# A change to a kernel

A Trainium2 kernel in raw Bass. Each change is traced through the code before it is run; then its result is given, and at the end why.

## The inputs

From the reference program:

~~~python
D_MODEL = 1024
BATCH = 1
SEQ = 1024
DEPTH = 1
HEAD_DIM = 64
GDN_HEADS = 6
GDN_DIM = GDN_HEADS * HEAD_DIM
GDN_CONV = 4
GDN_CHUNK = 64
NSA_HEADS = 6
NSA_KV_HEADS = 2
NSA_GROUP = NSA_HEADS // NSA_KV_HEADS
NSA_DIM = NSA_HEADS * HEAD_DIM
NSA_KV_DIM = NSA_KV_HEADS * HEAD_DIM
CMP_STRIDE = 16
CMP_LEN = 2 * CMP_STRIDE
SEL_BLOCK = 64
SEL_TOPK = 8
WINDOW = 512
Q_BLOCK = 128
CONV_CH = 256
CONV_WIDTH = 31
MIX_DIM = GDN_DIM + NSA_DIM + CONV_CH
D_FF = 2816
FFN_CONV = 3
ROPE_THETA = 10000.0
EPS = 1e-6
NEG = -1e30
FORCE = 1e4
SPLIT_SIZES = (GDN_DIM, GDN_DIM, GDN_DIM, GDN_DIM, GDN_HEADS, GDN_HEADS,
               NSA_DIM, NSA_KV_DIM, NSA_KV_DIM, NSA_KV_DIM, NSA_KV_DIM, NSA_KV_DIM, NSA_KV_DIM,
               3 * NSA_HEADS, 2 * CONV_CH)
IN_DIM = sum(SPLIT_SIZES)
kernel_name = "hybrid_gdn_nsa_conformer_block"
_drawn_inputs = setup_inputs
def setup_inputs(seed: int = 0) -> dict:
    key = jax.random.key(seed)
    ks = jax.random.split(key, 26)
    f32 = jnp.float32
    nrm = lambda k, shape, sc: jax.random.normal(k, shape, f32) * sc
    gain = lambda k, n: 1.0 + 0.05 * jax.random.normal(k, (DEPTH, n), f32)
    dt = jnp.exp(jax.random.uniform(ks[10], (DEPTH, GDN_HEADS), f32, math.log(1e-3), math.log(1e-1)))
    return {
        "x": jax.random.normal(ks[0], (BATCH, SEQ, D_MODEL), f32),
        "positions": (jnp.arange(SEQ, dtype=jnp.int32)[None, :]
                      + jax.random.randint(ks[1], (BATCH, 1), 0, SEQ, dtype=jnp.int32)),
        "norm_mix_pre": gain(ks[2], D_MODEL),
        "norm_mix_post": gain(ks[3], D_MODEL),
        "norm_ffn_pre": gain(ks[4], D_MODEL),
        "norm_ffn_post": gain(ks[5], D_MODEL),
        "w_in": nrm(ks[6], (DEPTH, D_MODEL, IN_DIM), D_MODEL ** -0.5),
        "w_out": nrm(ks[7], (DEPTH, MIX_DIM, D_MODEL), MIX_DIM ** -0.5),
        "gdn_conv_w": nrm(ks[8], (DEPTH, GDN_CONV, 3 * GDN_DIM), GDN_CONV ** -0.5),
        "gdn_a_log": jnp.log(jax.random.uniform(ks[9], (DEPTH, GDN_HEADS), f32, 1.0, 16.0)),
        "gdn_dt_bias": dt + jnp.log(-jnp.expm1(-dt)),
        "gdn_norm_g": gain(ks[11], HEAD_DIM),
        "nsa_cmp_wk": nrm(ks[12], (DEPTH, CMP_LEN, HEAD_DIM, HEAD_DIM), (CMP_LEN * HEAD_DIM) ** -0.5),
        "nsa_cmp_wv": nrm(ks[13], (DEPTH, CMP_LEN, HEAD_DIM, HEAD_DIM), (CMP_LEN * HEAD_DIM) ** -0.5),
        "nsa_cmp_pe_k": nrm(ks[14], (DEPTH, CMP_LEN, HEAD_DIM), 0.02),
        "nsa_cmp_pe_v": nrm(ks[15], (DEPTH, CMP_LEN, HEAD_DIM), 0.02),
        "cc_dw_w": nrm(ks[16], (DEPTH, CONV_WIDTH, CONV_CH), CONV_WIDTH ** -0.5),
        "cc_dw_b": nrm(ks[17], (DEPTH, CONV_CH), 0.02),
        "cc_ln_g": gain(ks[18], CONV_CH),
        "cc_ln_b": nrm(ks[19], (DEPTH, CONV_CH), 0.02),
        "ffn_w_up": nrm(ks[20], (DEPTH, D_MODEL, 2 * D_FF), D_MODEL ** -0.5),
        "ffn_conv_w": nrm(ks[21], (DEPTH, FFN_CONV, 2 * D_FF), FFN_CONV ** -0.5),
        "ffn_w_down": nrm(ks[22], (DEPTH, D_FF, D_MODEL), D_FF ** -0.5),
    }
def setup_inputs(seed=0):
    import zlib
    import numpy as np
    out = dict(_drawn_inputs(seed))
    spreads = {}
    factors = {'nsa_cmp_pe_k': 22.322, 'nsa_cmp_pe_v': 4.584, 'cc_dw_b': 3.027, 'cc_ln_b': 5.28}
    for name, (base, spread) in spreads.items():
        noise = np.random.default_rng([zlib.crc32(name.encode()), seed]).standard_normal(out[name].shape)
        drawn = base * np.exp(spread * noise) if base else spread * noise
        out[name] = __import__('jax').numpy.asarray(drawn.astype(out[name].dtype))
    for name, factor in factors.items():
        out[name] = (out[name] * factor).astype(out[name].dtype)
    return out
~~~

## The kernel

This version passes the check below. Parts that the changes do not touch are left out, as marked.

~~~python
import math
from contextlib import ExitStack
import numpy as np
import concourse.bass as bass
from concourse import mybir
F32 = mybir.dt.float32
BF16 = mybir.dt.bfloat16
I32 = mybir.dt.int32
ACT = mybir.ActivationFunctionType
ALU = mybir.AluOpType
AX = mybir.AxisListType
P = 128
S = 1024
D = 1024
NT = S // P
KD = D // P
HD = 64
GH = 6
GDIM = GH * HD
CH = 64
NH = 6
KV = 2
GRP = NH // KV
STRIDE = 16
CLEN = 32
NCMP = S // STRIDE - 1
# ... lines 27 to 41 left out
CM_BLOCKS = [(C_CU, 512), (C_GQ, 384), (C_GK, 384), (C_GV, 384), (C_NKC, 256)]
TM_BLOCKS = [(C_GZ, GDIM + 2 * GH), (C_NKS, 512), (C_NQ, NH * HD + 3 * NH)]
# ... lines 44 to 47 left out
    def view(self, at, shape, dtype=F32):
        words = int(np.prod(shape)) * (1 if dtype in (F32, I32) else 2) // (1 if dtype in (F32, I32) else 4)
        v = self.arena[:, at:at + words]
        if dtype != F32:
            v = v.bitcast(dtype)
        if len(shape) > 1:
            names = " ".join(f"d{i}" for i in range(len(shape)))
            v = v.rearrange(f"p ({names}) -> p {names}", **{f"d{i}": n for i, n in enumerate(shape)})
        return v
def bc(ap, dim, n):
    v = ap.unsqueeze(dim)
    shape = list(v.shape)
    shape[dim] = n
    return v.broadcast_to(shape)
class Count:
    def __init__(self, sem):
        self.sem, self.n = sem, 0
    def up(self, ins):
        ins.then_inc(self.sem, 1)
        self.n += 1
        return ins
    def settle(self, eng):
        eng.wait_ge(self.sem, self.n)
# ... lines 71 to 76 left out
BLOCKS = CM_BLOCKS + TM_BLOCKS
NCM = len(CM_BLOCKS)
# ... lines 79 to 82 left out
LEVELS = 6
# ... lines 84 to 217 left out
def build(nc, a, out, scratch):
    ctx = ExitStack()
    with ctx:
        sem_names = {}
        def sem(name):
            if name not in sem_names:
                sem_names[name] = ctx.enter_context(nc.semaphore(name))
            return sem_names[name]
# ... lines 226 to 229 left out
        R = Regions(arena)
        psum = ctx.enter_context(nc.psum_tensor("psum", [P, 8, 512], F32))
        hT_hi = R.view(0, [KD, S], BF16)
        hT_lo = R.view(4096, [KD, S], BF16)
        wst = [R.view(8192 + 1024 * c, [2, 512]) for c in range(4)]
        wb_hi = [R.view(12288 + 4096 * s, [KD, 512], BF16) for s in range(2)]
        wb_lo = [R.view(12288 + 4096 * s + 2048, [KD, 512], BF16) for s in range(2)]
# ... lines 237 to 251 left out
        at = [50272]
# ... lines 253 to 295 left out
        Ic = small([CH])
# ... lines 297 to 310 left out
        m1 = [8192]
        def mix1(shape, dtype=F32):
            w = int(np.prod(shape)) // (2 if dtype == BF16 else 1)
            v_ = R.view(m1[0], shape, dtype)
            m1[0] += w
            assert m1[0] <= 20480, m1
            return v_
        m2 = [40032]
        def mix2(shape, dtype=F32):
            w = int(np.prod(shape)) // (2 if dtype == BF16 else 1)
            v_ = R.view(m2[0], shape, dtype)
            m2[0] += w
            assert m2[0] <= 50272, m2
            return v_
        Umask = mix1([CH])
        SL = mix1([P])
        strict = mix1([CH])
        Ucum = mix1([P])
        half_ones = [mix1([P]) for _ in range(2)]
        blk_of = mix1([S], BF16)
        cmask = mix1([NT, CH], BF16)
        nm = mix1([LEVELS, CH])
        assert m1[0] <= 10240
        ctok = R.view(44128, [NT, CCH])
        cact = R.view(46176, [2, S])
# ... lines 336 to 355 stand in the diff
        mtmp = sq2.rearrange("p h d -> p (h d)").rearrange("p (h c) -> p h c", h=3)
        vcbd = mix1([3, P])
        kdec = [mix2([GH, HD]) for _ in range(2)]
# ... lines 359 to 365 stand in the diff
        oacc = mix2([NH, HD])
        otmp = mix2([NH, HD])
        mtmp_n = otmp.rearrange("p h d -> p (h d)").rearrange("p (h c) -> p h c", h=3)
        csc = mix2([NH, CH])
        cmpg = mix2([NSLC, NSLC])
        cmpe = mix2([NSLC, NSLC])
# ... lines 372 to 436 left out
        def conf_act(act):
# ... lines 438 to 445 left out
            act.activation(mix_hi[:, 6:8, :], cact, ACT.Copy).then_inc(sem("cc_hi"), 1)
        nsa_pt = [s for s in MIX if s[0] in ("Nq", "Nc2", "Nidx", "NT", "No")]
        def pt_use(step):
            return nsa_pt.index(step)
        nsa_slot = [s for s in nsa_pt if s[0] in ("Nc2", "NT")]
        def pts(step):
# ... lines 452 to 460 stand in the diff
            sp.dma_start(alog, a["gdn_a_log"][0].partition_broadcast(P)).then_inc(sem("gp_in"), 16)
            sp.wait_ge(sem("wc_zero"), 2)
            for w, dst, name in (("nsa_cmp_wk", wck, "wck_in"), ("nsa_cmp_wv", wcv, "wcv_in")):
                if dst is wcv:
                    sp.wait_ge(sem("wc_zero"), 4)
                for kv in range(KV):
                    r = slice(HD * kv, HD * kv + HD)
                    sp.dma_start(dst[r, :, HD * kv:HD * kv + HD], a[w][0].rearrange("l d e -> d l e")).then_inc(sem(name), 16)
# ... lines 469 to 472 left out
        def mixer_constants(pool, own, part):
# ... lines 474 to 478 left out
            if part == 0:
                pool.wait_ge(sem("w_hi"), 4 * len(BLOCKS))
                pool.wait_ge(sem("w_lo"), 4 * len(BLOCKS))
# ... lines 482 to 539 left out
        def mixer_pool(pool):
# ... lines 541 to 545 left out
            pool.tensor_tensor(mix_lo[:, 6:8, :], cact, mix_hi[:, 6:8, :], ALU.subtract).then_inc(sem("cc_lo"), 1)
# ... lines 547 to 552 left out
            o = kc[0:NCMP].rearrange("p (h e d) -> p h e d", h=2, e=2)
            c_ = vn.rearrange("p h d -> p (h d)")[0:NCMP, 0:P].rearrange("p (h e d) -> p h e d", h=2, e=2)
# ... lines 555 to 562 stand in the diff
                pool.wait_ge(sem("g_n"), 2 * t + 2)
                scaled(kb, kn, beta, t).then_inc(sem("g_kq"), 1)
                scaled(qg, qn, EG, t).then_inc(sem("g_kq"), 1)
                pool.wait_ge(sem("g_kq"), 2 * t + 2)
                scaled(kbg, kb, EG, t).then_inc(sem("g_kk2"), 1)
# ... lines 568 to 570 left out
            def A3a(t):
                if t:
                    pool.wait_ge(sem("g_uwm"), 2 * t)
# ... lines 574 to 587 stand in the diff
            def C2(t):
                pool.wait_ge(sem("c_hi"), t + 1)
                tok = slice(t * P, (t + 1) * P)
                pool.tensor_tensor(mix_lo[:, 0:3, tok], mtmp, mix_hi[:, 0:3, tok], ALU.subtract).then_inc(sem("m_lo"), 1)
            def Nc1(t):
                if t == 0:
                    pool.wait_ge(sem("n_pcn"), 1)
                    pool.affine_select(out=csc, in_=csc, compare_op=ALU.is_ge, fill=0.0, base=-(CLEN - 1),
# ... lines 596 to 599 left out
            def Nc3(t):
                add(t, 0)
            def Ne(t, kind):
                if kind == 0:
                    add(t, 1)
            def No(t):
                pool.wait_ge(sem("n_hi"), t + 1)
                tok = slice(t * P, (t + 1) * P)
                pool.tensor_tensor(mix_lo[:, 3:6, tok], mtmp_n, mix_hi[:, 3:6, tok], ALU.subtract).then_inc(sem("mn_lo"), 1)
# ... lines 609 to 615 stand in the diff
                    steps[step[0]](*step[1:])
        def mixer_act(act):
            flat = lambda x: x.rearrange("p h d -> p (h d)")
# ... lines 619 to 625 left out
            act.activation(stat_c, zab[:, :, GDIM + GH:], ACT.Exp, scale=-1.0).then_inc(sem("gp_e"), 1)
# ... lines 627 to 630 left out
            for c in range(2):
                for par, rows in enumerate((LO, HI)):
                    src = psum[rows, 4, 128 + 64 * c:176 + 64 * c].rearrange("p (t h e) -> p t h e", t=NT, e=2)[:, :, :, par]
                    act.activation(EGL[rows, :, c, :], src, ACT.Exp).then_inc(sem("gp_exp"), 1)
# ... lines 635 to 637 left out
            for p, kv in ((0, 0), (1, 0), (2, 1)):
                act.activation(vcbd[0:NCMP, p, 0:HD], vc[:, HD * kv:HD * kv + HD], ACT.Copy).then_inc(sem("vc_out"), 1)
# ... lines 640 to 650 stand in the diff
                act.wait_ge(sem("g_ss"), t + 1)
                act.activation(rs, ss, ACT.Ln, bias=eps_c).then_inc(sem("g_ln"), 1)
                act.wait_ge(sem("g_ln"), t + 1)
                act.activation(rs, rs, ACT.Exp, scale=-0.5).then_inc(sem("g_rs"), 1)
            def A2a(t):
                act.wait_ge(sem("g_t1"), 2 * t + 2)
# ... lines 657 to 665 stand in the diff
            def X(t, l):
                act.wait_ge(sem("g_Xm"), 4 * t + l)
                act.activation(flat(Xc), psum[:, 1, 0:GDIM], ACT.Copy).then_inc(sem("g_X"), 1)
            def XT(t, l):
                act.wait_ge(sem("g_Tm"), LEVELS * t + l + 1)
                act.activation(flat(Tc), psum[:, 0, 0:GDIM], ACT.Copy).then_inc(sem("g_Tc"), 1)
            def A4(t):
                act.wait_ge(sem("g_uwm"), 2 * t + 1)
                act.activation(flat(uu[t % 2]), psum[:, 0, 0:GDIM], ACT.Copy).then_inc(sem("g_uw"), 1)
                act.wait_ge(sem("g_uwm"), 2 * t + 2)
                act.activation(flat(nwT[t % 2]), psum[:, 1, 0:GDIM], ACT.Copy, scale=-1.0).then_inc(sem("g_uw"), 1)
            def C1(t):
                act.wait_ge(sem("b_o"), t + 1)
                if t:
                    act.wait_ge(sem("m_lo"), t)
                act.activation(flat(sq2), psum[:, 3, 0:GDIM], ACT.Square).then_inc(sem("c_sq"), 1)
# ... lines 682 to 686 left out
            def C2(t):
                act.wait_ge(sem("c_tp"), t + 1)
                tok = slice(t * P, (t + 1) * P)
                act.activation(flat(mtmp), psum[:, 2, 0:GDIM], ACT.Copy, scale=gng).then_inc(sem("c_m"), 1)
                act.wait_ge(sem("c_m"), t + 1)
                act.activation(mix_hi[:, 0:3, tok], mtmp, ACT.Copy).then_inc(sem("c_hi"), 1)
            def Nq(t):
                act.wait_ge(sem("n_ptm"), pt_use(("Nq", t)) + 1)
                ps = psum[:, 6, 0:GDIM].rearrange("p (g c) -> p g c", g=GRP)
                act.activation(qpad[LO, 0], ps[LO], ACT.Copy).then_inc(sem("n_q"), 1)
                act.activation(qpad[HI, 1], ps[HI], ACT.Copy).then_inc(sem("n_pt"), 1)
            def Nc1(t):
# ... lines 699 to 718 left out
                act.activation(pts(("NT", t, kind, h, n))[:, 0:(b1 - b0) * P], psum[:, 6, 0:(b1 - b0) * P], ACT.Copy).then_inc(sem("n_pt"), 1)
            def No(t):
# ... lines 721 to 725 left out
            def WO(c):
                act.wait_ge(*late(f"wo_st{c % 4}", 16 * (c // 4 + 1)))
                act.activation(wo_hi[:, c], wo_st[c % 4], ACT.Copy).then_inc(late("wo_hi")[0], 1)
            run(dict(WO=WO, A1a=A1a, A1s=A1s, A2a=A2a, A2b=A2b, A3a=A3a, X=X, XT=XT, A4=A4, C1=C1, C1s=C1s, C2=C2, Nq=Nq, Nc1=Nc1, Nc2=Nc2,
                     Nidx=Nidx, Ns=Ns, NT=NT_, No=No))
        def mixer_dve(v):
            flat = lambda x: x.rearrange("p h d -> p (h d)")
            own = Count(sem("dve_own2"))
            def then(ins):
                own.up(ins)
                own.settle(v)
# ... lines 737 to 745 left out
            v.scalar_tensor_tensor(out=g3, in0=g3, scalar=-1.0, in1=bc(alog, 1, NT), op0=ALU.mult, op1=ALU.mult).then_inc(sem("graw"), 1)
            then(v.tensor_scalar(stat_c, stat_c, 1.0, None, ALU.add))
            then(v.reciprocal(beta.rearrange("p (t h) -> p t h", h=GH), stat_c))
            then(v.tensor_scalar(gate, gate, 1.0, None, ALU.add))
            then(v.reciprocal(gate, gate))
            v.wait_ge(sem("kc_mm"), 1)
            ps = psum[0:NCMP, 6, 0:P].rearrange("p (c d) -> p c d", d=32)
            for tab, dst in ((cos_t, vn), (sin_t, on)):
# ... lines 754 to 762 stand in the diff
            def A1n(t):
                v.wait_ge(sem("g_rs"), t + 1)
                v.scalar_tensor_tensor(out=qn, in0=psum[:, 0, 0:GDIM].rearrange("p (h d) -> p h d", h=GH), scalar=HD ** -0.5,
                                       in1=bc(rs[:, 0:GH], 2, HD), op0=ALU.mult, op1=ALU.mult).then_inc(sem("g_n"), 1)
                v.tensor_tensor(kn, psum[:, 1, 0:GDIM].rearrange("p (h d) -> p h d", h=GH), bc(rs[:, GH:], 2, HD), ALU.mult)\
                    .then_inc(sem("g_n"), 1)
            def A1b(t):
                v.wait_ge(sem("g_v"), t + 1)
                v.tensor_tensor(vb, psum[:, 0, 0:GDIM].rearrange("p (h d) -> p h d", h=GH),
# ... lines 772 to 808 stand in the diff
                v.wait_ge(sem("b_vm"), n + 1)
                v.tensor_tensor(flat(vn)[rows], psum[rows, 2, 0:GDIM], flat(uu[t % 2])[rows], ALU.add).then_inc(sem("b_vn"), 1)
                v.wait_ge(sem("b_o1"), n + 1)
                then(v.tensor_tensor(Sbd, Sbd, bc(EGL[:, t, c], 2, P), ALU.mult))
            def B2(t, c):
                n = 2 * t + c
                v.wait_ge(sem("b_dm"), n + 1)
                ps = psum[:, 2, 0:GDIM].rearrange("p (h c) -> p h c", h=3)
                for rows in (LO, HI):
                    v.tensor_tensor(Sbd[rows, :, rows], Sbd[rows, :, rows], ps[rows, :, rows], ALU.add).then_inc(sem("b_S"), 1)
            def C1r(t):
                v.wait_ge(sem("c_sq"), t + 1)
                v.tensor_reduce(ss2, sq2, AX.X, ALU.add).then_inc(sem("c_ss"), 1)
            def C1n(t):
                v.wait_ge(sem("c_rs"), t + 1)
                v.tensor_tensor(on, psum[:, 3, 0:GDIM].rearrange("p (h d) -> p h d", h=GH), bc(rs2, 2, HD), ALU.mult).then_inc(sem("c_on"), 1)
            gates = gate.rearrange("p t (h k) -> p t h k", k=3)
            heads = lambda ap: ap.rearrange("p (h d) -> p h d", h=NH)
            def Nc1(t):
                v.wait_ge(sem("n_cm"), t + 1)
                ps = heads(psum[:, 4, 0:GDIM])
# ... lines 830 to 832 left out
                v.tensor_tensor(csc, ps, bc(cmx, 2, CH), ALU.subtract).then_inc(sem("n_csc"), 1)
            def Nc1b(t):
# ... lines 835 to 838 left out
            def Nc3(t):
# ... lines 840 to 873 left out
            def Ne(t, kind):
                v.wait_ge(sem("n_exp"), s_use(t, kind, NH - 1) + 1)
                then(v.reciprocal(coef, psums[:, NH * kind:NH * kind + NH]))
                then(v.tensor_tensor(coef, coef, gates[:, t, :, 1 + kind], ALU.mult))
                v.wait_ge(sem("n_om"), 3 * t + (1 if kind else 3))
                o = heads(psum[:, 7, 0:GDIM])
                if kind:
                    if t:
                        v.wait_ge(sem("n_ptm"), pt_use(("No", t - 1)) + 1)
                    v.tensor_tensor(oacc, o, bc(coef, 2, HD), ALU.mult).then_inc(sem("n_oc"), 1)
# ... lines 884 to 890 stand in the diff
            pe.wait_ge(sem("cc_tok"), NT)
            for cat, w, bank, name, out_ in ((kcat, wck, 6, "wck_in", "kc_mm"), (vcat, wcv, 7, "wcv_in", "vc_mm")):
                pe.wait_ge(sem(name), 32)
                for l in range(CLEN):
                    lhs = cat[:, l // STRIDE, l:l + STRIDE * (NCMP - 1) + 1:STRIDE]
                    ins = pe.matmul(psum[0:NCMP, bank, 0:P], lhs, w[:, l], start=(l == 0), stop=(l == CLEN - 1))
# ... lines 897 to 911 left out
            flat = lambda x: x.rearrange("p h d -> p (h d)")
# ... lines 913 to 920 left out
            def A1b(t):
                pe.wait_ge(sem("g_n"), 2 * t + 2)
                tok = slice(t * P, (t + 1) * P)
# ... lines 924 to 926 left out
            def A2a(t):
                blocks(1, flat(kn), "g_t1")
                pe.wait_ge(sem("g_vb"), t + 1)
                pe.wait_ge(sem("g_kq"), 2 * t + 2)
                blocks(0, flat(kb), "g_t1")
# ... lines 932 to 993 stand in the diff
                pe.wait_ge(sem("g_uw"), 2 * t + 2)
                if n:
# ... lines 996 to 998 left out
                for p in range(3):
                    ins = pe.matmul(psum[rows, 2, p * P:(p + 1) * P], nwT[t % 2][:, p, rows], Sbd[:, p], start=True, stop=True)
# ... lines 1001 to 1003 left out
                for p in range(3):
                    ins = pe.matmul(psum[rows, 3, p * P:(p + 1) * P], qgT[t % 2][:, p, rows], Sbd[:, p], start=(p == 0), stop=True,
                                    skip_group_check=True)
                ins.then_inc(sem("b_o1"), 1)
            def B2(t, c):
                rows = (LO, HI)[c]
                pe.wait_ge(sem("b_vn"), 2 * t + c + 1)
                for p in range(3):
                    ins = pe.matmul(psum[:, 2, p * P:(p + 1) * P], flat(kdec[t % 2])[rows, p * P:(p + 1) * P],
# ... lines 1013 to 1023 stand in the diff
                blocks(2, flat(on), "c_tp")
            def pt_free(step):
# ... lines 1026 to 1033 left out
            def Nc1(t):
# ... lines 1035 to 1059 left out
            def Nc3(t):
# ... lines 1061 to 1072 left out
            def Ns(t, kind, h):
# ... lines 1074 to 1082 left out
                for c0 in range(k0, k1, 4):
                    c1 = min(c0 + 4, k1)
                    bank = 4 + (c0 - k0) // 4
# ... lines 1086 to 1090 left out
                    if sel:
                        ins = pe.matmul(o, selT[0:NSLC, kv], blk_of[0:NSLC, c0 * P:c1 * P], start=False, stop=True,
                                    skip_group_check=True)
# ... lines 1094 to 1098 left out
            def NT_(t, kind, h, n):
# ... lines 1100 to 1103 left out
                k0, _ = key_blocks(t, kind)
# ... lines 1105 to 1108 left out
            def NV(t, kind, h, n):
# ... lines 1110 to 1116 left out
                for b in range(b0, b1):
                    ins = pe.matmul(psum[:, 7, h * HD:(h + 1) * HD], pts(("NT", t, kind, h, n))[:, (b - b0) * P:(b - b0 + 1) * P],
                                    vsw[:, b, kind, kv * HD:kv * HD + HD], start=(h == 0 and b == k0), stop=True,
                                    skip_group_check=True)
                if h == NH - 1 and b1 == k1:
                    ins.then_inc(sem("n_om"), 1)
            def No(t):
# ... lines 1124 to 1128 left out
            run(dict(A1a=A1a, A1b=A1b, A2a=A2a, A2b=A2b, A3a=A3a, A3b=A3b, M=M, X=X, XT=XT, A4=A4, B1=B1, B2=B2, B3=B3,
                     C2=C2, Nq=Nq, Nc1=Nc1, Nc2=Nc2, Nc3=Nc3, Nidx=Nidx, Ns=Ns, NT=NT_, NV=NV, No=No))
# ... lines 1131 to 1308 left out
        def up_dve(v):
            taps = pcol[:, PC_FCONV:PC_FCONV + 6 * NF].rearrange("p (l j) -> p l j", j=NF)
            def body(i, first):
                for s in range(2):
# ... lines 1313 to 1318 left out
                    for g in range(2):
                        ps = up_ps[s][:, g]
# ... lines 1321 to 1423 left out
        def down_pe(pe):
# ... lines 1425 to 1441 left out
            for m in range(2):
# ... lines 1443 to 1445 left out
                    for s in range(2):
                        step(2 * i + s, s, m, "")
                if m == 0:
# ... lines 1449 to 1454 stand in the diff
        def silu(act, c):
            act.wait_ge(sem("conv_done"), c + 1)
            act.activation(qkvT[:, c], qkvT[:, c], ACT.Silu).then_inc(sem("qkv_ready"), 1)
        def kt_copy(act, t):
            act.wait_ge(sem("kT_done"), t + 1)
            act.activation(kT2[:, :, t * P:(t + 1) * P],
                           tp_ps[t % 2][:, 0:256].rearrange("p (w c) -> p w c", w=2), ACT.Copy).then_inc(sem("kT_out"), 1)
        def h_gain(v, t):
# ... lines 1463 to 1465 left out
            ps = cm_ps[t % 2].rearrange("p (k c) -> p k c", k=KD)
            v.tensor_tensor(x_hg[t % 2], ps, bc(pcol[:, PC_GMIX:PC_GMIX + KD], 2, P), ALU.mult).then_inc(sem("h_gained"), 1)
# ... lines 1468 to 1477 left out
        def _(sp):
# ... lines 1479 to 1491 left out
            for half in range(2):
                c = slice(HD * half, HD * half + HD)
                sp.dma_start(prow[PC_GNG:PC_GNG + 1, 0, c], a["gdn_norm_g"]).then_inc(sem("prow_in"), 16)
                sp.dma_start(prow[4:4 + CLEN, 2, c], a["nsa_cmp_pe_k"][0]).then_inc(sem("prow_in"), 16)
                sp.dma_start(prow[36:36 + CLEN, 2, c], a["nsa_cmp_pe_v"][0]).then_inc(sem("prow_in"), 16)
# ... lines 1497 to 1499 left out
            sp.dma_start(pos_i[0:NCMP, NT:NT + 1],
                         a["positions"][0, CLEN - 1:S].rearrange("(n o) -> n o", o=1)[0:(NCMP - 1) * STRIDE + 1:STRIDE, :],
# ... lines 1502 to 1513 stand in the diff
                        sp.dma_start(wst[c][:, :, 0:384], wv[c][:, :, col:col + 384]).then_inc(sem(f"w_st{c}"), 16)
                        sp.dma_start(wst[c][:, :, 384:402], wv[c][:, :, C_NG:C_NG + 18]).then_inc(sem("w_gate"), 16)
                    elif (col, n) == TM_BLOCKS[1]:
                        sp.dma_start(wst[c][:, :, 0:n], wv[c][:, :, col:col + n]).then_inc(sem(f"w_st{c}"), 16)
                    else:
                        sp.dma_start(wst[c][:, :, 0:n], wv[c][:, :, col:col + n]).then_inc(sem(f"w_st{c}"), 16)
# ... lines 1520 to 1524 left out
        def _(pool):
            own = Count(sem("pool_own"))
            own_consts = Count(sem("pool_own2"))
            pool.memset(prow, 0.0).then_inc(sem("prow_zeroed"), 1)
            pool.memset(pos_i, 0).then_inc(sem("pos_zeroed"), 1)
            own.up(pool.memset(eps_c, EPS))
            own.up(pool.memset(ident, 0.0))
            own.up(pool.memset(identb, 0.0))
            own.settle(pool)
# ... lines 1534 to 1536 left out
            for t in range(NT):
                pool.wait_ge(sem("h_hi"), t + 1)
# ... lines 1539 to 1550 stand in the diff
                    for t in range(NT):
                        s = t % 2
# ... lines 1553 to 1558 left out
                        pool.tensor_tensor(o[:, :, :, 0, :], vc[:, :, :, 0, :], vs[:, :, :, 1, :], ALU.subtract).then_inc(sem("rot"), 1)
# ... lines 1560 to 1562 left out
                if b == NCM + 2:
                    for t in range(NT):
# ... lines 1565 to 1574 left out
                        pool.tensor_tensor(o[:, :, :, 0, :], vc[:, :, :, 0, :], vs[:, :, :, 1, :], ALU.subtract).then_inc(sem("rot"), 1)
# ... lines 1576 to 1583 left out
        def _(act):
            act.wait_ge(sem("pool_own"), 3)
            for t in range(NT):
                act.wait_ge(sem(f"x_in{t % 4}"), 16 * (t // 4 + 1))
                act.activation(psum[:, 4:6, :].rearrange("p a b -> p (a b)"), x_in[t % 4], ACT.Square,
# ... lines 1589 to 1610 stand in the diff
            act.wait_ge(sem("rope_arg"), 2)
            act.activation(cos_t, turns, ACT.Sin).then_inc(sem("rope_tab"), 1)
            i = 0
            for b in range(NCM):
                for _, j in [x for x in CM_ORDER if x[0] == b]:
                    ps = cm_ps[i % 2]
                    act.wait_ge(sem("cm_done"), i + 1)
                    if b == 0:
                        if j < 2:
                            act.activation(cacc[:, j], ps, ACT.Copy).then_inc(sem("cu_out"), 1)
                        else:
                            act.wait_ge(sem("pcol_ready"), 3)
                            act.wait_ge(sem("rope_tab"), 2)
                            act.activation(glu[:, j - 2], ps, ACT.Tanh, scale=0.5).then_inc(sem("cu_out"), 1)
# ... lines 1625 to 1635 left out
            for b in range(3):
                for t in range(NT):
                    n = b * NT + t
                    act.wait_ge(sem("tm_done"), n + 1)
                    ps = tm_ps[n % 2]
# ... lines 1641 to 1659 left out
        def _(v):
# ... lines 1661 to 1684 left out
            for t in range(NT):
                v.wait_ge(sem("rms"), t + 1)
                own.up(v.reciprocal(rstd[:, t:t + 1], rms[:, t:t + 1]))
                own.settle(v)
# ... lines 1689 to 1691 left out
                if t == 0:
                    v.wait_ge(sem("pcol_tp"), 3)
                    for j in range(3):
                        v.tensor_copy(pcol[:, j * P:(j + 1) * P], psum[:, 6, j * P:(j + 1) * P]).then_inc(sem("pcol_ready"), 1)
                    v.wait_ge(sem("pcol_ready"), 3)
# ... lines 1697 to 1703 stand in the diff
            def cc_taps(c, s0, s1):
                for s in range(s0, s1):
                    col = PC_CCW + 2 * (CW - 1 - s) + c
                    w = pcol[:, col:col + 1]
                    if s == 0:
                        own.up(v.tensor_scalar(cacc[:, c], glu[:, c], w, pcol[:, PC_CCB + c:PC_CCB + c + 1], ALU.mult, ALU.add))
                    else:
                        own.settle(v)
# ... lines 1712 to 1714 left out
            for b in range(NCM):
                for _, j in [x for x in CM_ORDER if x[0] == b]:
                    ps = cm_ps[i % 2]
# ... lines 1718 to 1734 left out
                    elif b == 4:
                        v.wait_ge(sem("cm_done"), i + 1)
                        dst = (kcat, vcat)[j]
# ... lines 1738 to 1750 left out
            for b in (1, 2):
                for t in range(NT):
                    n = b * NT + t
                    ps = tm_ps[n % 2]
# ... lines 1755 to 1781 left out
        def _(pe):
# ... lines 1783 to 1803 left out
            for b in range(NCM):
                pe.wait_ge(sem("w_lo"), 4 * b + 4)
                for _, j in [x for x in CM_ORDER if x[0] == b]:
# ... lines 1807 to 1816 left out
                    ps = cm_ps[i % 2]
# ... lines 1818 to 1825 left out
            for b in range(3):
                B = NCM + b
                n_cols = BLOCKS[B][1]
                pe.wait_ge(sem("w_lo"), 4 * B + 4)
                for t in range(NT):
# ... lines 1831 to 1837 left out
                    ps = tm_ps[n % 2][:, 0:n_cols]
# ... lines 1839 to 1874 left out
~~~

## The check

Each version is built for the chip and then run in the instruction-level simulator with its race detector on. The run must end, and the outputs must be finite and agree with the reference within bounds. A version can fail by a data race, a semaphore race, a deadlock, NaN or inf, wrong values, a read of memory that it has not written, or a refusal by the build. The simulator fills memory that was never written with NaN and refuses most reads of bytes that still belong to an earlier tile.

## Change 1, to the kernel above

~~~diff
--- before.py
+++ after.py
@@ -336,20 +336,17 @@
         mix_hi = R.view(0, [KD, S], BF16)
         mix_lo = R.view(4096, [KD, S], BF16)
         qn, kn, kb, kbg, qg, vb = [mix1([GH, HD]) for _ in range(6)]
-        MIbd = mix1([GH, P])
         kTn = mix1([3, P])
-        kbTp = mix1([3, 2, P])
-        qTp = mix1([3, 2, P])
+        kbT = mix1([3, P])
+        qT = mix1([3, P])
         Drhs = mix1([GH, CH])
         DTc = mix1([GH, CH])
         DTs = mix1([GH, CH])
         LTc = mix1([GH, CH])
-        sq = R.view(m1[0] - GH * CH, [2 * GH, HD])
-        QTc = mix1([GH, CH])
-        LTbd = mix1([GH, P])
-        Tbd = mix1([GH, P])
+        sq = mix1([2 * GH, HD])
         Xc, Tc, MIc = Drhs, qg, kb
         Sbd = mix1([3, P])
+        m1[0] = 14336 + CLEN * P
         vn = mix1([GH, HD])
         on = mix1([GH, HD])
         sq2 = mix1([GH, HD])
@@ -359,7 +356,7 @@
         qgT = [mix2([3, P]) for _ in range(2)]
         uu = [mix2([GH, HD]) for _ in range(2)]
         nwT = [mix2([3, P]) for _ in range(2)]
-        QTbd = [mix2([GH, P]) for _ in range(2)]
+        QTc = [mix2([GH, CH]) for _ in range(2)]
         qpad = mix2([KV, GRP, P])
         Pb = [mix2([S]) for _ in range(2)]
         PTs = [mix2([512]) for _ in range(2)]
@@ -452,9 +449,6 @@
             return PTs[nsa_slot.index(step) % 2]
         def s_use(t, kind, h):
             return 2 * NH * t + NH * (1 - kind) + h
-        def bd(dst, src, rows):
-            c = slice(rows.start, rows.stop)
-            return dst[rows, :, c], src[rows]
         LO, HI = slice(0, CH), slice(CH, P)
         def mixer_loads(sp):
             sp.dma_start(dtb, a["gdn_dt_bias"][0].partition_broadcast(P)).then_inc(sem("gp_in"), 16)
@@ -555,8 +549,7 @@
             s_ = on.rearrange("p h d -> p (h d)")[0:NCMP, 0:P].rearrange("p (h e d) -> p h e d", h=2, e=2)
             pool.tensor_tensor(o[:, :, 0, :], c_[:, :, 0, :], s_[:, :, 1, :], ALU.subtract).then_inc(sem("kc_rot"), 1)
             pool.tensor_tensor(o[:, :, 1, :], s_[:, :, 0, :], c_[:, :, 1, :], ALU.add).then_inc(sem("kc_rot"), 1)
-            for m in (qpad, qTp, QTbd[0], QTbd[1]):
-                pool.memset(m, 0.0).then_inc(sem("mix_zero"), 1)
+            pool.memset(qpad, 0.0).then_inc(sem("mix_zero"), 1)
             def scaled(dst, src, by, t):
                 return pool.tensor_tensor(dst, src, bc(by[:, GH * t:GH * t + GH], 2, HD), ALU.mult)
             def A1b(t):
@@ -574,14 +567,6 @@
                 pool.tensor_tensor(Drhs, bc(Umask, 1, GH), bc(graw[:, GH * t:GH * t + GH], 2, CH), ALU.mult).then_inc(sem("g_drhs"), 1)
                 pool.wait_ge(sem("g_DT"), t + 1)
                 pool.tensor_tensor(DTs, DTc, bc(strict, 1, GH), ALU.mult).then_inc(sem("g_DTs"), 1)
-            def A3b(t):
-                pool.wait_ge(sem("g_QTc"), t + 1)
-                if t >= 2:
-                    pool.wait_ge(sem("b_o"), t - 1)
-                for rows in (LO, HI):
-                    d_, s_ = bd(QTbd[t % 2], QTc, rows)
-                    pool.tensor_copy(d_, s_).then_inc(sem("g_QT"), 1)
-                pool.wait_ge(sem("g_QT"), 2 * t + 2)
             def C1(t):
                 pool.wait_ge(sem("c_on"), t + 1)
                 pool.tensor_tensor(on, on, zab[:, t, 0:GDIM].rearrange("p (h d) -> p h d", h=GH), ALU.mult).then_inc(sem("c_og"), 1)
@@ -609,7 +594,7 @@
             def WO(c):
                 pool.wait_ge(*late("wo_hi", c + 1))
                 pool.tensor_tensor(wo_lo[:, c], wo_st[c % 4], wo_hi[:, c], ALU.subtract).then_inc(late("wo_lo")[0], 1)
-            run(dict(WO=WO, A1b=A1b, A3a=A3a, A3b=A3b, C1n=C1, C2=C2, Nc1b=Nc1, Nc3=Nc3, Ne=Ne, No=No))
+            run(dict(WO=WO, A1b=A1b, A3a=A3a, C1n=C1, C2=C2, Nc1b=Nc1, Nc3=Nc3, Ne=Ne, No=No))
         def run(steps):
             for step in MIX:
                 if step[0] in steps:
@@ -640,11 +625,9 @@
             act.activation(flat(qn)[0:NCMP, P:2 * P], vc, ACT.Copy).then_inc(sem("vc_out"), 1)
             act.wait_ge(sem("kcT_mm"), 1)
             act.activation(kcT, psum[:, 2, 0:CH], ACT.Copy).then_inc(sem("kcT_out"), 1)
-            act.wait_ge(sem("mix_zero"), 4)
+            act.wait_ge(sem("mix_zero"), 1)
             def A1a(t):
                 act.wait_ge(sem("g_qk"), t + 1)
-                if t:
-                    act.wait_ge(sem("g_QT"), 2 * t)
                 for i in range(2):
                     act.activation(flat(sq)[:, GDIM * i:GDIM * i + GDIM], psum[:, i, 0:GDIM], ACT.Square).then_inc(sem("g_sq"), 1)
             def A1s(t):
@@ -657,9 +640,7 @@
                 act.activation(kTn, psum[:, 1, 0:GDIM].rearrange("p (h c) -> p h c", h=3), ACT.Copy).then_inc(sem("g_kT"), 1)
             def A2b(t):
                 act.wait_ge(sem("g_t2"), 2 * t + 2)
-                ps = psum[:, 1, 0:GDIM].rearrange("p (h c) -> p h c", h=3)
-                for par, rows in enumerate((LO, HI)):
-                    act.activation(qTp[rows, :, par, :], ps[rows], ACT.Copy).then_inc(sem("g_qT"), 1)
+                act.activation(flat(qT), psum[:, 1, 0:GDIM], ACT.Copy).then_inc(sem("g_qT"), 1)
             def A3a(t):
                 act.wait_ge(sem("g_D"), t + 1)
                 act.activation(flat(DTc), psum[:, 0, 0:GDIM], ACT.Exp).then_inc(sem("g_DT"), 1)
@@ -754,9 +735,7 @@
                 v.tensor_tensor(flat(dst)[0:NCMP, 0:P].rearrange("p (c d) -> p c d", d=32), ps, bc(tab[0:NCMP, NT], 1, 4), ALU.mult)\
                     .then_inc(sem("kc_mul"), 1)
             v.wait_ge(sem("vc_mm"), 1)
-            for m in (kbTp, LTbd, MIbd, Tbd, Sbd):
-                own.up(v.memset(m, 0.0))
-            own.settle(v)
+            then(v.memset(Sbd, 0.0))
             def A1r(t):
                 v.wait_ge(sem("g_sq"), 2 * t + 2)
                 v.tensor_reduce(ss, sq, AX.X, ALU.add).then_inc(sem("g_ss"), 1)
@@ -772,37 +751,23 @@
                                 bc(beta[:, GH * t:GH * t + GH], 2, HD), ALU.mult).then_inc(sem("g_vb"), 1)
             def A2a(t):
                 v.wait_ge(sem("g_t1"), 2 * t + 2)
-                ps = psum[:, 0, 0:GDIM].rearrange("p (h c) -> p h c", h=3)
-                for par, rows in enumerate((LO, HI)):
-                    v.tensor_copy(kbTp[rows, :, par, :], ps[rows]).then_inc(sem("g_kbT"), 1)
+                v.tensor_copy(flat(kbT), psum[:, 0, 0:GDIM]).then_inc(sem("g_kbT"), 1)
             def A2b(t):
                 v.wait_ge(sem("g_t2"), 2 * t + 2)
                 v.tensor_copy(flat(qgT[t % 2]), psum[:, 0, 0:GDIM]).then_inc(sem("g_qgT"), 1)
             def A3a(t):
                 v.wait_ge(sem("g_DTs"), t + 1)
                 v.wait_ge(sem("g_kk"), t + 1)
-                then(v.tensor_tensor(flat(LTc), psum[:, 1, 0:GDIM], flat(DTs), ALU.mult))
-                for rows in (LO, HI):
-                    d_, s_ = bd(LTbd, LTc, rows)
-                    v.tensor_copy(d_, s_).then_inc(sem("g_LT"), 1)
+                v.tensor_tensor(flat(LTc), psum[:, 1, 0:GDIM], flat(DTs), ALU.mult).then_inc(sem("g_LT"), 1)
             def A3b(t):
                 v.wait_ge(sem("g_qk2"), t + 1)
-                if t:
-                    v.wait_ge(sem("g_QT"), 2 * t)
-                v.tensor_tensor(flat(QTc), psum[:, 0, 0:GDIM], flat(DTc), ALU.mult).then_inc(sem("g_QTc"), 1)
+                if t >= 2:
+                    v.wait_ge(sem("b_o"), t - 1)
+                v.tensor_tensor(flat(QTc[t % 2]), psum[:, 0, 0:GDIM], flat(DTc), ALU.mult).then_inc(sem("g_QTc"), 1)
             def M(t, l):
                 v.wait_ge(sem("g_M"), LEVELS * t + l + 1)
                 v.tensor_tensor(MIc, psum[:, 0, 0:GDIM].rearrange("p (h c) -> p h c", h=GH), bc(nm[:, l], 1, GH), ALU.mult)\
                     .then_inc(sem("g_MIc"), 1)
-                v.wait_ge(sem("g_MIc"), LEVELS * t + l + 1)
-                for rows in (LO, HI):
-                    d_, s_ = bd(MIbd, MIc, rows)
-                    v.tensor_copy(d_, s_).then_inc(sem("g_MI"), 1)
-            def XT(t, l):
-                v.wait_ge(sem("g_Tc"), LEVELS * t + l + 1)
-                for rows in (LO, HI):
-                    d_, s_ = bd(Tbd, Tc.rearrange("p h d -> p (h d)").rearrange("p (h c) -> p h c", h=GH), rows)
-                    v.tensor_copy(d_, s_).then_inc(sem("g_Tbd"), 1)
             def B1(t, c):
                 rows = (LO, HI)[c]
                 n = 2 * t + c
@@ -884,7 +849,7 @@
                 else:
                     v.wait_ge(sem("n_acc"), 2 * t + 1)
                     v.tensor_tensor(otmp, o, bc(coef, 2, HD), ALU.mult).then_inc(sem("n_ot"), 1)
-            run(dict(A1r=A1r, A1n=A1n, A1b=A1b, A2a=A2a, A2b=A2b, A3a=A3a, A3b=A3b, M=M, XT=XT, B1=B1, B2=B2, C1r=C1r,
+            run(dict(A1r=A1r, A1n=A1n, A1b=A1b, A2a=A2a, A2b=A2b, A3a=A3a, A3b=A3b, M=M, B1=B1, B2=B2, C1r=C1r,
                      C1n=C1n, Nc1=Nc1, Nc1b=Nc1b, Nc3=Nc3, Nr=Nr, Ns=Ns, Ne=Ne))
         def mixer_pe(pe):
             pe.wait_ge(sem("rot_mul"), 2 * NT)
@@ -932,62 +897,63 @@
             def A2b(t):
                 pe.wait_ge(sem("g_kT"), t + 1)
                 blocks(1, flat(qn), "g_t2")
-                pe.wait_ge(sem("g_kbT"), 2 * t + 2)
+                pe.wait_ge(sem("g_kbT"), t + 1)
                 blocks(0, flat(qg), "g_t2")
+            own = Count(sem("pe_half"))
+            def quarters(product, s):
+                for swap in range(2):
+                    for h in range(GH):
+                        par = (LO, HI)[h % 2]
+                        ins = product(h, par, (LO, HI)[h % 2 ^ swap])
+                    if swap == 0:
+                        own.up(ins)
+                        own.settle(pe)
+                ins.then_inc(sem(s), 1)
             def products(bank, rhs, s):
-                for c, rows in enumerate((LO, HI)):
-                    for p in range(3):
-                        ins = pe.matmul(psum[rows, bank, p * P:(p + 1) * P].rearrange("p (e i) -> p e i", e=2),
-                                        kTn[:, p, rows], rhs[:, p, :, rows], start=True, stop=True)
-                ins.then_inc(sem(s), 1)
+                quarters(lambda h, par, rows: pe.matmul(psum[rows, bank, h * CH:(h + 1) * CH], kTn[par, h // 2, rows],
+                                                        rhs[par, h // 2, rows], start=True, stop=True), s)
+            def per_chunk(out, lhs, rhs, start=True):
+                for h in range(GH):
+                    for rows in (LO, HI):
+                        ins = pe.matmul(out[rows, h * CH:(h + 1) * CH], lhs[rows, h], rhs[rows, h], start=start, stop=True,
+                                        skip_group_check=True)
+                return ins
             def A3a(t):
                 pe.wait_ge(sem("g_qgT"), t + 1)
                 pe.wait_ge(sem("g_drhs"), t + 1)
                 o = psum[:, 0, 0:GDIM].rearrange("p (h c) -> p h c", h=GH)
                 pe.matmul(o, identb, bc(maskD, 1, GH), start=True, stop=True, skip_group_check=True)
                 pe.matmul(o, SL, Drhs, start=False, stop=True, skip_group_check=True).then_inc(sem("g_D"), 1)
-                pe.wait_ge(sem("g_qT"), 2 * t + 2)
-                products(1, kbTp, "g_kk")
+                pe.wait_ge(sem("g_qT"), t + 1)
+                products(1, kbT, "g_kk")
             def A3b(t):
                 pe.wait_ge(sem("g_DT"), t + 1)
-                products(0, qTp, "g_qk2")
+                products(0, qT, "g_qk2")
             def M(t, l):
                 if l == 0:
                     pe.wait_ge(sem("g_QTc"), t + 1)
-                    pe.wait_ge(sem("g_LT"), 2 * t + 2)
+                    pe.wait_ge(sem("g_LT"), t + 1)
                 else:
                     pe.wait_ge(sem("g_Tc"), LEVELS * t + l)
                     if l >= 2:
                         pe.wait_ge(sem("g_X"), 4 * t + l - 1)
                 o = psum[:, 0, 0:GDIM].rearrange("p (h c) -> p h c", h=GH)
                 pe.matmul(o, identb, bc(negI, 1, GH), start=True, stop=True, skip_group_check=True)
-                x = [Ic] * GH if l == 0 else [(MIc if l == 1 else Xc)[:, h] for h in range(GH)]
-                for h in range(GH):
-                    ins = pe.matmul(o[:, h], LTbd[:, h], x[h], start=False, stop=True, skip_group_check=True)
-                ins.then_inc(sem("g_M"), 1)
+                x = bc(Ic, 1, GH) if l == 0 else MIc if l == 1 else Xc
+                per_chunk(psum[:, 0, :], LTc, x, start=False).then_inc(sem("g_M"), 1)
             def X(t, l):
                 pe.wait_ge(sem("g_MIc"), LEVELS * t + l + 1)
-                pe.wait_ge(sem("g_Tbd"), 2 * (LEVELS * t + l))
-                for h in range(GH):
-                    ins = pe.matmul(psum[:, 1, h * CH:(h + 1) * CH], Tbd[:, h], MIc[:, h], start=True, stop=True)
-                ins.then_inc(sem("g_Xm"), 1)
+                pe.wait_ge(sem("g_Tc"), LEVELS * t + l)
+                per_chunk(psum[:, 1, :], Tc, MIc).then_inc(sem("g_Xm"), 1)
             def XT(t, l):
-                pe.wait_ge(sem("g_MI"), 2 * (LEVELS * t + l + 1))
-                tc_ = Tc.rearrange("p h d -> p (h d)")
-                for h in range(GH):
-                    r = Ic if l == 0 else tc_[:, h * CH:(h + 1) * CH]
-                    ins = pe.matmul(psum[:, 0, h * CH:(h + 1) * CH], MIbd[:, h], r, start=True, stop=True)
-                ins.then_inc(sem("g_Tm"), 1)
+                pe.wait_ge(sem("g_MIc"), LEVELS * t + l + 1)
+                per_chunk(psum[:, 0, :], MIc, bc(Ic, 1, GH) if l == 0 else Tc).then_inc(sem("g_Tm"), 1)
             def A4(t):
-                pe.wait_ge(sem("g_Tbd"), 2 * LEVELS * (t + 1))
+                pe.wait_ge(sem("g_Tc"), LEVELS * (t + 1))
                 pe.wait_ge(sem("g_kk2"), 2 * t + 2)
-                for h in range(GH):
-                    ins = pe.matmul(psum[:, 0, h * HD:(h + 1) * HD], Tbd[:, h], vb[:, h], start=True, stop=True)
-                ins.then_inc(sem("g_uwm"), 1)
-                for h in range(GH):
-                    rows = (LO, HI)[h % 2]
-                    ins = pe.matmul(psum[rows, 1, (h // 2) * P:(h // 2 + 1) * P], kbg[:, h], Tbd[:, h], start=True, stop=True)
-                ins.then_inc(sem("g_uwm"), 1)
+                per_chunk(psum[:, 0, :], Tc, vb).then_inc(sem("g_uwm"), 1)
+                quarters(lambda h, par, rows: pe.matmul(psum[par, 1, (h // 2) * P + rows.start:(h // 2) * P + rows.stop],
+                                                        kbg[rows, h], Tc[rows, h], start=True, stop=True), "g_uwm")
             def B1(t, c):
                 n = 2 * t + c
                 rows = (LO, HI)[c]
@@ -1013,11 +979,8 @@
                                     flat(vn)[rows, p * P:(p + 1) * P], start=True, stop=True)
                 ins.then_inc(sem("b_dm"), 1)
             def B3(t):
-                pe.wait_ge(sem("g_QT"), 2 * t + 2)
-                for h in range(GH):
-                    ins = pe.matmul(psum[:, 3, h * HD:(h + 1) * HD], QTbd[t % 2][:, h], vn[:, h], start=False, stop=True,
-                                    skip_group_check=True)
-                ins.then_inc(sem("b_o"), 1)
+                pe.wait_ge(sem("g_QTc"), t + 1)
+                per_chunk(psum[:, 3, :], QTc[t % 2], vn, start=False).then_inc(sem("b_o"), 1)
             def C2(t):
                 pe.wait_ge(sem("c_og"), t + 1)
                 pe.wait_ge(sem("b_S"), 4 * t + 4)
@@ -1449,6 +1412,17 @@
                     pe.wait_ge(*late("a_lo", NF))
                 step(NF - 2, 0, m, "")
                 step(NF - 1, 1, m, "last")
+        def split_hi_part(act, b, c):
+            n = BLOCKS[b][1]
+            act.wait_ge(sem(f"w_st{c}"), 16 * (b + 1))
+            if b == NCM + 2:
+                act.wait_ge(sem("w_gate"), 64)
+            act.activation(wb_hi[b % 2][:, 2 * c:2 * c + 2, 0:n], wst[c][:, :, 0:n], ACT.Copy).then_inc(sem("w_hi"), 1)
+        def split_lo_part(eng, b, c):
+            n = BLOCKS[b][1]
+            eng.wait_ge(sem("w_hi"), 4 * b + c + 1)
+            eng.tensor_tensor(wb_lo[b % 2][:, 2 * c:2 * c + 2, 0:n], wst[c][:, :, 0:n],
+                              wb_hi[b % 2][:, 2 * c:2 * c + 2, 0:n], ALU.subtract).then_inc(sem("w_lo"), 1)
         def h_hi(act, t):
             act.wait_ge(sem("h_gained"), t + 1)
             act.activation(hT_hi[:, :, t * P:(t + 1) * P], x_hg[t % 2], ACT.Copy).then_inc(sem("h_hi"), 1)
@@ -1502,12 +1476,14 @@
                          allow_slow_non_contiguous=True
                          ).then_inc(sem("pos_in"), 16)
             sp.dma_start(inv_t, a["inv"][0].partition_broadcast(P)).then_inc(sem("pos_in"), 16)
-            for t in range(4, NT):
+            def x_load(t):
                 sp.wait_ge(sem("h_scaled"), t - 3)
                 sp.dma_start(x_in[t % 4], x_d[0, t * P:(t + 1) * P, :]).then_inc(sem(f"x_in{t % 4}"), 16)
             wv = w_in[0].rearrange("(c k p) n -> c p k n", k=2, p=P)
             for b, (col, n) in enumerate(BLOCKS):
                 for c in range(4):
+                    if b == 0:
+                        x_load(4 + c)
                     if b:
                         sp.wait_ge(sem("w_lo"), 4 * (b - 1) + c + 1)
                     if (col, n) == TM_BLOCKS[2]:
@@ -1539,12 +1515,9 @@
                 pool.tensor_tensor(hT_lo[:, :, t * P:(t + 1) * P], x_hg[t % 2], hT_hi[:, :, t * P:(t + 1) * P],
                                    ALU.subtract).then_inc(sem("h_lo"), 1)
             def split_lo(b):
-                n = BLOCKS[b][1]
                 for c in range(4):
-                    pool.wait_ge(sem("w_hi"), 4 * b + c + 1)
-                    pool.tensor_tensor(wb_lo[b % 2][:, 2 * c:2 * c + 2, 0:n], wst[c][:, :, 0:n],
-                                       wb_hi[b % 2][:, 2 * c:2 * c + 2, 0:n], ALU.subtract).then_inc(sem("w_lo"), 1)
-            split_lo(0)
+                    split_lo_part(pool, b, c)
+            pool.wait_ge(sem("w_lo"), 4)
             split_lo(1)
             for b in range(len(BLOCKS)):
                 if b == NCM + 1:
@@ -1589,22 +1562,20 @@
                                accum_out=ssq[:, t:t + 1]).then_inc(sem("ssq"), 1)
                 act.wait_ge(sem("ssq"), t + 1)
                 act.activation(rms[:, t:t + 1], ssq[:, t:t + 1], ACT.Sqrt, bias=eps_c, scale=1.0 / D).then_inc(sem("rms"), 1)
-                if t >= 1:
-                    h_hi(act, t - 1)
+                if t >= 2:
+                    h_hi(act, t - 2)
+                if t >= 4:
+                    split_hi_part(act, 0, t - 4)
+            h_hi(act, NT - 2)
             h_hi(act, NT - 1)
             def split_hi(b):
-                n = BLOCKS[b][1]
                 if b >= 2:
                     if b - 2 < NCM:
                         act.wait_ge(sem("cm_done"), CM_AFTER[b - 2])
                     else:
                         act.wait_ge(sem("tm_done"), NT * (b - 1 - NCM))
                 for c in range(4):
-                    act.wait_ge(sem(f"w_st{c}"), 16 * (b + 1))
-                    if b == NCM + 2:
-                        act.wait_ge(sem("w_gate"), 64)
-                    act.activation(wb_hi[b % 2][:, 2 * c:2 * c + 2, 0:n], wst[c][:, :, 0:n], ACT.Copy).then_inc(sem("w_hi"), 1)
-            split_hi(0)
+                    split_hi_part(act, b, c)
             split_hi(1)
             act.wait_ge(sem("rope_arg"), 1)
             act.activation(sin_t, ang, ACT.Sin).then_inc(sem("rope_tab"), 1)
@@ -1697,7 +1668,10 @@
                     own.up(v.tensor_scalar(pcol[:, PC_CCW:PC_CCW + 62], pcol[:, PC_CCW:PC_CCW + 62], 0.5, None, ALU.mult))
                 if t >= 1:
                     h_gain(v, t - 1)
+                if t >= 5:
+                    split_lo_part(v, 0, t - 5)
             h_gain(v, NT - 1)
+            split_lo_part(v, 0, 3)
             rope_tables()
             i = 0
             conv_at = [0]
~~~

### Trace

1. Hunks in order.
- mix1: the block-diagonal buffers go, `kbT`/`qT` become [3,128], `sq` gets its own space, `m1[0]` jumps to 18432.
- mix2: `QTbd` [6,128]×2 becomes `QTc` [6,64]×2. `bd` is removed.
- Pool: one memset on `mix_zero`; A3b and `g_QT` are removed.
- ACT: `mix_zero` ≥1, no `g_QT` wait, one `qT` copy.
- DVE: only `Sbd` is zeroed; `g_kbT` and `g_LT` count once per tile; `g_MI`, `g_Tbd` and XT are removed.
- PE: `quarters` and `per_chunk` issue 64×64 matmuls into banks 0, 1, 3; new semaphore `pe_half`.
- Front: block 0's hi split moves into ACT's loop and its lo split to DVE; x loads interleave with `wst` loads.

2. mix1 in words. The constants take 1792 and end at 9984. Six tiles of 384 end at 12288. Then `kTn` 12288, `kbT` 12672, `qT` 13056, `Drhs` 13440, `DTc` 13824, `DTs` 14208, `LTc` 14592, `sq` 14976, `Sbd` 15744–16128. After the jump: `vn` 18432, `on` 18816, `sq2` 19200, `vcbd` 19584–19968, under 20480. The jump skips 14336 + 32×128, which is the size of a compression weight; its view is left out. `Sbd` lies inside that range, and its memset follows `v.wait_ge(sem("vc_mm"), 1)`.

3. mix2 shifts down 768: `QTc` 43104–43872, `qpad` –44640, `Pb` –46688, `PTs` –47712, `oacc` –48096, `otmp` –48480. Do `oacc` and `otmp` now overlap `cact` (46176–48224)? They do. ACT reads `cact` in `conf_act` and Pool reads it for `cc_lo`, ahead of the `qpad` memset. DVE's Ne writes follow `n_exp` from ACT, whose steps follow `mix_zero` ≥1. A direct `cc_lo` wait and Nc3's body are left out. `mix_zero` has one printed increment, matching the wait.

4. Does anything read bytes that only the removed memsets wrote? `kbT`, `qT`, `LTc`, `MIc`, `Tc` and `QTc` are each written over all 128×384 elements from PSUM before PE reads them. `quarters` covers 6 heads × 2 halves, so all 384 columns on both halves are written.

5. Values.
- `products`: the old column was p·128 + e·64, with the pad selecting parity e. The new one is h·64 with h = 2p+e, contracting over `par`. For h=3: `kTn[HI,1,rows]`, columns 192–256, the same product.
- `per_chunk`: a block-diagonal lhs gave out[rows] = lhs[rows]ᵀ·rhs[rows], which is now issued directly.
- A4, h=5, rows LO: `psum[HI,1,256:320]` = `kbg[LO,5]`ᵀ·`Tc[LO,5]`, the first half of the old output.

6. Written-bits. `start=True` clears bits but not data, and nothing accumulates in X, XT, A4 or `products`. M's `identb` matmul sets columns 0–383 on all quadrants before the `start=False` adds. In B3, B1's `start=(p == 0)` leaves 0–383 set on each half, so the `QTc` product adds.

7. Do row tiles collide? The Trainium skill, "PSUM — Partial Sum Buffer", measures the collision for two row tiles writing one bank × quadrant. It also quotes a stricter vendor rule for the whole bank.
- `per_chunk` sends tile LO to partitions 0–63 and tile HI to 64–127, which are disjoint quadrants.
- `quarters` swap 0 does the same and swap 1 crosses them. `own.settle(pe)` on `pe_half` (1, 2, 3 for t=0; 24 at t=7) stands between the two.
- M's half tiles follow a full-array matmul, which is another tiling mode.
At quadrant granularity this is closed. A bank-wide check would flag it.
Operands start at partition 0 or 64 on both SBUF sides and outputs are fp32 PSUM, so the tile positions are legal.

8. Counts per tile. `g_kbT`, `g_qT`, `g_LT` and `g_QTc` rise by 1, with waits t+1. `g_Tc` rises by 6: X(0,1) needs 1, A4(7) needs 48. `g_uwm` rises by 2. No printed wait on `g_QT`, `g_MI` or `g_Tbd` remains.

9. Overwrites. The Trainium skill, "TensorE: Matmul & The Clock Gate", states that matmuls end in program order.
- `MIc`: DVE M(l+1) follows `g_M`, and PE M(l+1) waited on `g_Tc`, which follows XT(l)'s read.
- `Tc`: ACT rewrites it after `g_Tm`. That covers XT(l), and covers X(l) if MIX puts X before XT; MIX is left out.
- `qg` (= `Tc`) at t+1: Pool waits `g_n`, chained through `g_rs`, `g_ss`, `g_sq` to `g_qk`. A1a(t+1) reuses bank 0, which A4(t) fills.
- XT's bank 0 write waits `g_MIc`, DVE's read of that bank.
- `QTc[t%2]`: at t=2 `b_o` ≥1 is B3(0); at t=7 ≥6 is B3(5).

10. Waits lost with removed blocks. ACT's `g_QT` wait guarded `sq` against `QTc`/`LTc`, and that alias is gone. `sq` itself is guarded by `g_ss` in A1s(t−1). With Pool's `g_QTc` wait gone, `DTs` and `Drhs` at t+1 are held by `g_uwm` ≥2t, behind `g_LT`. `DTc` at t+1 follows `g_D`, behind M's `g_QTc` wait.

11. Front cycle? ACT trip 4 needs `w_st0`, issued after `h_scaled` ≥1 from DVE trip 0. ACT trip 7 needs `w_st3` after `h_scaled` ≥4, and `h_gained` ≥6 from DVE trip 6. DVE trip 5 needs `w_hi` ≥1 from ACT trip 4, trip 7 needs ≥3, the tail needs ≥4 from ACT trip 7. `h_gain(7)` reuses `x_hg[1]`, released by h_hi(5) in ACT trip 7 and by Pool's lo. Every edge listed here points backwards in t.

12. `w_lo` now has two incrementers. DVE gives 1–4. Pool's first increment follows `pool.wait_ge(sem("w_lo"), 4)`, so each threshold has one meaning. DVE's subtract has both SBUF inputs starting at partition 0.

13. Lost edge. `w_lo` ≥4 formerly came from Pool after all eight `hT_lo` writes. Now it comes from DVE after `h_gain(7)`, and says nothing of h_hi(6), h_hi(7) or the last `h_lo`. PE's block 0 reads `hT`. Whether PE waits on `h_lo` itself stands in lines 1783–1803 and 1807–1816, which are left out. The addresses of `x_in` and `x_hg`, against the earlier `wb_hi[0]`/`wb_lo[0]` writes, are left out too.

14. Weighing. No printed line gives a fault that is certain on every schedule. Two faults are possible, both races: the `hT` edge of step 13, which would be met first, and a bank-wide row-tile check from step 7. The riskiest fully printed access is the crossed half of `quarters`, closed by `own.settle(pe)`. The forecast is a pass, with moderate confidence.

Verdict before the run: it passes the check (chance of passing: 56 in 100).

### Result

The version passed the check.

## Why change 1 passed

A near version failed with a data race:

~~~text
PsumBankConflict: PSUM bank conflict (core 0): PE WRITE(psum) and the earlier PE WRITE(psum) both use PSUM bank 1, partitions 64-95, and nothing orders them: the earlier instruction is PE instruction #1550 and engine PE is only synchronized with PE instructions through #1546. PSUM collision: two Tensor Engine matmuls from different row tiles (stationary operands at SBUF partitions 64 and 0, tiling mode 64x64) write the same PSUM bank quadrant (partitions 64-127 and 64-127) without ordering. The PE array runs different row tiles of one tiling mode concurrently; on trn2 this is NRT error 1004 (PSUM_COLLISION) at 4 or more fp32 columns per matmul and silently wrong sums at 1-2 columns.
[cut]
~~~

From that version to this one:

~~~diff
--- before.py
+++ after.py
@@ -900,13 +900,17 @@
                 pe.wait_ge(sem("g_kbT"), t + 1)
                 blocks(0, flat(qg), "g_t2")
+            own = Count(sem("pe_half"))
+            def quarters(product, s):
+                for swap in range(2):
+                    for h in range(GH):
+                        par = (LO, HI)[h % 2]
+                        ins = product(h, par, (LO, HI)[h % 2 ^ swap])
+                    if swap == 0:
+                        own.up(ins)
+                        own.settle(pe)
+                ins.then_inc(sem(s), 1)
             def products(bank, rhs, s):
-                for p in range(3):
-                    for c0 in range(2):
-                        for e, par in enumerate((LO, HI)):
-                            rows = (LO, HI)[c0 ^ e]
-                            h = 2 * p + e
-                            ins = pe.matmul(psum[rows, bank, h * CH:(h + 1) * CH], kTn[par, p, rows], rhs[par, p, rows],
-                                            start=True, stop=True)
-                ins.then_inc(sem(s), 1)
+                quarters(lambda h, par, rows: pe.matmul(psum[rows, bank, h * CH:(h + 1) * CH], kTn[par, h // 2, rows],
+                                                        rhs[par, h // 2, rows], start=True, stop=True), s)
             def per_chunk(out, lhs, rhs, start=True):
                 for h in range(GH):
@@ -949,11 +953,6 @@
                 pe.wait_ge(sem("g_kk2"), 2 * t + 2)
                 per_chunk(psum[:, 0, :], Tc, vb).then_inc(sem("g_uwm"), 1)
-                for p in range(3):
-                    for c0 in range(2):
-                        for e, par in enumerate((LO, HI)):
-                            rows = (LO, HI)[c0 ^ e]
-                            ins = pe.matmul(psum[par, 1, p * P + rows.start:p * P + rows.stop], kbg[rows, 2 * p + e],
-                                            Tc[rows, 2 * p + e], start=True, stop=True)
-                ins.then_inc(sem("g_uwm"), 1)
+                quarters(lambda h, par, rows: pe.matmul(psum[par, 1, (h // 2) * P + rows.start:(h // 2) * P + rows.stop],
+                                                        kbg[rows, h], Tc[rows, h], start=True, stop=True), "g_uwm")
             def B1(t, c):
                 n = 2 * t + c
~~~

The riskiest place was the new 64×64 matmuls whose row tile and output half are chosen separately: `products` and the second half of A4. The rule comes from the Trainium skill, "PSUM — Partial Sum Buffer": two TensorE writes from different row tiles of one tiling mode into one bank × quadrant collide. The message states the same rule.

The near version's `products` loop issued, for p=0: row tile LO to partitions 0–63, HI to 64–127, then LO to 64–127 with no wait. The second and third matmuls fit the message: bank 1, stationary operands at partitions 64 and 0, both writing 64–127. The bank fits `products(1, kbT, "g_kk")`. That call is the likely pair, since the message names the earlier write only by id, #1550 (#1546 is the last PE instruction that PE was synchronized with), and A4's old loop crosses tiles in bank 1 too.

In `quarters`, each `swap` pass sends each row tile to one output half only. `own.up(ins)` and `own.settle(pe)` make PE wait for the last matmul of pass 0 to complete before pass 1 crosses the halves. `per_chunk` needs no such wait, because `out[rows]` and `lhs[rows, h]` share `rows`. The vendor guide quoted on that skill page says that different row tiles cannot access one bank at the same time, whatever the quadrants. The message checks by quadrant, and a simulator pass does not settle that difference on the chip.

The trace in hindsight. Step 7 decided it, naming the collision rule and `own.settle(pe)`. Its "swap 0 does the same" holds for A4 too: there the output partitions are `par` and the row tile is `rows`, and the two match at swap 0. Step 10 has an index slip: at tile t+1 Pool's A3a waits for `g_uwm` ≥ 2(t+1), not ≥ 2t. Only that value covers A4(t), so its conclusion stands. The recount holds: mix1 ends at 19968, `otmp` at 48480, `pe_half` reaches 24. The result settles, for the simulator, the `hT` edge of step 13 and the bank-wide check, which the message shows is per quadrant. Steps 2, 3, 9 (MIX order, A1a) and 13 rested on left-out lines.

To carry over. When zero-padded full-array matmuls are replaced by 64×64 tiles, list the row tile and the output bank × quadrant of each matmul in issue order.
